# A change to a kernel

A Trainium2 kernel in raw Bass. Each change is traced through the code before it is run; then its result is given, and at the end why.

## The inputs

From the reference program:

~~~python
D_MODEL = 1024
BATCH = 1
SEQ = 512
DEPTH = 2
DEC_BATCH = 8
DEC_SEQ = 4
PAST_LEN = 4096
PAGE_SIZE = 128
D_MIX = 2 * D_MODEL
D_CONV = D_MIX // 2
D_SSD = D_MIX - D_CONV
SSD_HEAD_DIM = 64
SSD_HEADS = D_SSD // SSD_HEAD_DIM
SSD_GROUPS = 2
SSD_HEADS_PER_GROUP = SSD_HEADS // SSD_GROUPS
SSD_STATE = 128
SSD_CONV = 4
SSD_CHUNK = 128
SHORT_CONV = 3
D_XBC = D_SSD + 2 * SSD_GROUPS * SSD_STATE
D_IN_PROJ = 3 * D_CONV + D_SSD + D_XBC + SSD_HEADS
D_FF = 2816
N_EXPERTS = 8
TOP_K = 2
D_FF_EXPERT = D_FF // TOP_K
N_DENSE = (DEPTH + 1) // 2
N_MOE = DEPTH // 2
EPS = 1e-6
kernel_name = 'hymba_style_shortconv_ssd_hybrid_step'
~~~

The reference program's inputs, by name, type and shape:

~~~text
x_prompt: float32 [1, 512, 1024]
x_sample: float32 [8, 4, 1024]
c_prompt: float32 [1, 1024]
c_sample: float32 [8, 1024]
state_conva: float32 [2, 8, 2, 1024]
state_convb: float32 [2, 8, 3, 1536]
state_ssm: float32 [2, 8, 16, 64, 128]
ada_w: float32 [2, 1024, 6144]
ada_b: float32 [2, 6144]
norm_pre_mix: float32 [2, 1024]
norm_post_mix: float32 [2, 1024]
norm_pre_ffn: float32 [2, 1024]
norm_post_ffn: float32 [2, 1024]
w_in: float32 [2, 1024, 5648]
w_out: float32 [2, 2048, 1024]
conva_w: float32 [2, 3, 1024]
convb_w: float32 [2, 4, 1536]
convb_b: float32 [2, 1536]
dt_bias: float32 [2, 16]
a_log: float32 [2, 16]
d_skip: float32 [2, 16]
ssd_norm: float32 [2, 1024]
ffd_w_gate: float32 [1, 1024, 2816]
ffd_w_up: float32 [1, 1024, 2816]
ffd_w_down: float32 [1, 2816, 1024]
moe_router: float32 [1, 1024, 8]
moe_w_gate: float32 [1, 8, 1024, 1408]
moe_w_up: float32 [1, 8, 1024, 1408]
moe_w_down: float32 [1, 8, 1408, 1024]
~~~

## The kernel

This version passes the check below. Parts that the changes do not touch are left out, as marked.

~~~python
from contextlib import ExitStack
import numpy as np
import concourse.bass as bass
from concourse import mybir
ALU = mybir.AluOpType
ACT = mybir.ActivationFunctionType
F32 = mybir.dt.float32
F32R = mybir.dt.float32r
AX_X = mybir.AxisListType.X
P = 128
D = 1024
KT = D // P
SEQ = 512
NB, TS = 8, 4
NS = NB * TS
T = SEQ + NS
HALF = T // 2
DEPTH = 2
HEADS, HD, NST = 16, 64, 128
GROUPS = 2
GH = HEADS // GROUPS
GT = KT // GROUPS
CH = 128
NCH = SEQ // CH
XBC = 12
FT = 11
NE = 8
NEXP = (2, NE)
CAP = P
MAXU = (2 * T + NE * (CAP - 1)) // CAP
SLAB = KT * P
SLABMAX = FT * P
# ... lines 33 to 37 left out
SUPT = 4 * SUP
EARLY, GAP = 0, 3
def columns(*fields):
    at, out = 0, {}
# ... lines 42 to 50 left out
N_XBC, N_MIX, N_GU, N_DOWN = XBC, 4 * KT, 2 * FT, KT
EP = (N_GU + N_DOWN) // 2
# ... lines 53 to 81 stand in the diff
    def step(self, ins):
        ins.then_inc(self.sem, 1)
        self.n += 1
# ... lines 85 to 90 left out
    def leave(self, outer, times):
        base, n, each = outer
        assert self.n == each, (self.n, each)
        self.base, self.n = base, n + times * each
# ... lines 95 to 101 stand in the diff
            return where.enter_context(nc.sbuf_tensor(name, shape, dt))
        def sem(name):
            return ctx.enter_context(nc.semaphore(name))
# ... lines 105 to 107 left out
        whi = sb("whi", [P, 2, SLABMAX], F32R)
        wlo = sb("wlo", [P, 2, SLABMAX], F32R)
        with ExitStack() as conditioning:
            modT = sb("modT", [P, SUPT, 32], F32, conditioning)
        tables = sb("tables", [P, 2 * SLAB])
# ... lines 113 to 126 left out
        wreg = sb("wreg", [P, 6480])
# ... lines 128 to 138 left out
            nar_hi = sb("nar_hi", [P, KT * HEADS], F32R, narrow)
            nar_lo = sb("nar_lo", [P, KT * HEADS], F32R, narrow)
        with ExitStack() as experts:
            hid_hi = sb("hid_hi", [P, FT, T], F32R, experts)
            hid_lo = sb("hid_lo", [P, FT, T], F32R, experts)
            f = sb("f", [P, KT, T], F32, experts)
        with ExitStack() as routed:
            rawr = sb("rawr", [P, RAWS, RAW_COLS], F32, routed)
            with ExitStack() as rows_out:
                htok = sb("htok", [P, NCH + 1, D], F32, rows_out)
            xu = sb("xu", [P, D], F32, routed)
            yu = sb("yu", [P, D], F32, routed)
# ... lines 151 to 156 stand in the diff
            before_c = sb("before_c", [P, NCH + 2, NE], F32, routed)
# ... lines 158 to 168 stand in the diff
        ps = ctx.enter_context(nc.psum_tensor("ps", [P, 8, 512], F32))
        def con(name):
# ... lines 171 to 175 left out
        def view(buf, at, *shape):
            v = buf[:, at:at + int(np.prod(shape))]
            if len(shape) == 2:
                v = v.rearrange("p (a b) -> p a b", a=shape[0])
            if len(shape) == 3:
                v = v.rearrange("p (a b c) -> p a b c", a=shape[0], b=shape[1])
            return v
# ... lines 183 to 186 left out
        def over(v, n):
            return v.unsqueeze(len(v.shape)).broadcast_to([*v.shape, n])
        ident, tri, ones = con("ident"), con("tri"), con("ones").to_broadcast([P, P])
# ... lines 190 to 199 left out
        S = view(xreg, 2048, GROUPS, GH * HD)
# ... lines 201 to 240 left out
        sq = view(wreg, 0, KT, T)
        rstd = view(wreg, KT * T, T)
# ... lines 243 to 259 stand in the diff
            return ring[:, g % RING, 0:kn * ns * P].rearrange("p (k s c) -> p k s c", k=kn, s=ns)
        pr = view(tables, 1024, 5, NE)
# ... lines 262 to 265 left out
        PRIME = 2
        params_in, x_in = sem("params_in"), sem("x_in")
        raw_landed = [sem("raw_landed0"), sem("raw_landed1")]
        hi_split = sem("hi_split")
        lo_split = sem("lo_split")
        slabs_used = sem("slabs_used")
# ... lines 272 to 278 left out
        x_ready = sem("x_ready")
        act_steps, dve_steps = sem("act_steps"), sem("dve_steps")
        narhi_ready, nar_ready, nar_done, nar_taken = (sem("narhi_ready"), sem("nar_ready"), sem("nar_done"),
                                                       sem("nar_taken"))
# ... lines 283 to 300 left out
        y_out, staged, units_free = sem("y_out"), sem("staged"), sem("units_free")
# ... lines 302 to 318 stand in the diff
                                                     sem("smp_taken"))
        FIRST, USES = [], []
        pair = 0
        for L in range(DEPTH):
# ... lines 323 to 342 left out
        LAST_ORDER = (NCH, *range(NCH))
        @block.sync
        def _(sp):
# ... lines 346 to 354 left out
            for L in range(DEPTH):
                first = FIRST[L]
# ... lines 357 to 362 left out
                def expert(u, e):
                    with sp.Fori(0, FT) as j:
                        load_pair(u * EP + j + first["exp"], lambda s: w_gu0[e, j * 2 + s], SLAB)
                    with sp.Fori(0, N_DOWN // 2) as j:
                        load_pair(u * EP + j + (FT + first["exp"]), lambda s: w_dn0[e, j * 2 + s], SLABMAX)
                if L == 0:
# ... lines 369 to 402 stand in the diff
                    sp.dma_start(y_rows[n], yu[:, :]).then_inc(y_last, 16)
# ... lines 404 to 410 stand in the diff
            def ada_load(M, ks):
                for k in ks:
                    to, landed, _ = ada_slot(M, k)
                    if M != EARLY:
                        pool.wait_ge(ada_used, KT * M + k - ADA_RING + 1)
                    pool.dma_start(to.rearrange("p (n c) -> p n c", n=SUP),
                                   w_ada[SUP * M:SUP * (M + 1), k].rearrange("n p c -> p n c")).then_inc(landed, 16)
            ada_load(EARLY, range(KT))
            for L in range(DEPTH):
# ... lines 420 to 468 left out
                if L == 0:
                    pool.wait_ge(slabs_used, FIRST[0]["outB"] * 2 + PRIME)
                    ada_load(GAP, range(KT))
                pool.wait_ge(windows_out, 64 * (L + 1))
# ... lines 473 to 509 stand in the diff
            def hi(m, s, cols, where=None):
                src, landed, value = where or (raw[:, s, :], raw_landed[s], m * 16 + 16)
                act.wait_ge(landed, value)
                act.wait_ge(slabs_used, m * 2 + (s + 1))
                nc.scalar.copy(whi[:, s, 0:cols], src[:, 0:cols]).then_inc(hi_split, 1)
            def used(m, s):
                act.wait_ge(slabs_used, m * 2 + (s + 1 + PRIME))
            def load_silu():
                st.step(nc.scalar.activation(warm[:, :], con("eps"), ACT.Silu))
                st.settle()
# ... lines 520 to 550 left out
            for L in range(DEPTH):
# ... lines 552 to 673 left out
                else:
                    for c in range(NCH + 1):
                        rows = CH if c < NCH else NS
                        act.wait_ge(tok_turned, c + 1)
                        nc.scalar.copy(htok[0:rows, c, :].rearrange("p (a b) -> p a b", a=2),
                                       ps[0:rows, 2 * (c % 2):2 * (c % 2) + 2, :]).then_inc(rows_ready, 1)
                        if c == 0:
                            act.wait_ge(router_x, 1)
# ... lines 682 to 688 stand in the diff
                    def gate(u, c):
                        n = min(2, FT - 2 * c) * CAP
                        act.wait_ge(grp_used, u * NGRP + (RING + min(2 * c + 2, NGRP)))
                        act.wait_ge(made, u * NCHUNK + (c + NCHUNK - 1))
# ... lines 693 to 695 left out
                    def hid_upper(u, c):
                        n = min(2, FT - 2 * c) * CAP
                        act.wait_ge(hid_turned, u * NCHUNK + (c + 3))
                        nc.scalar.copy(hid_r_hi[:, 2 * c:2 * c + n // CAP, :].rearrange("p j t -> p (j t)"),
                                       ps[:, 6 + c % 2, 0:n]).then_inc(hidr_hi, 1)
                    def rows_upper(value):
                        act.wait_ge(xu_turned, value)
                        nc.scalar.copy(hu_hi[:, :, :].rearrange("p (a k) t -> p a (k t)", a=2), ps[:, 4:6, :]
# ... lines 704 to 722 stand in the diff
                            if g % 2 == 1 and g < 2 * NCHUNK:
                                gate(u, g // 2)
                            if g in TURN_AFTER:
# ... lines 726 to 731 stand in the diff
                    act.wait_ge(grp_used, n * NGRP + 4)
                    nc.scalar.copy(yu[:, SEQ:D], ps[:, 3, :]).then_inc(y_end, 1)
                    def square(i):
                        c = LAST_ORDER[i]
                        rows = CH if c < NCH else NS
                        act.wait_ge(y_summed, i + 1)
                        nc.scalar.activation(y_got_tile(0, c)[0:rows], y_got_tile(1, c)[0:rows], ACT.Square,
# ... lines 739 to 745 stand in the diff
                            square(i - 1)
# ... lines 747 to 752 left out
                    for i, c in enumerate(LAST_ORDER):
                        rows = CH if c < NCH else NS
# ... lines 755 to 763 left out
        def _(dve):
# ... lines 765 to 773 left out
            def link(ins):
                st.step(ins)
                st.settle()
            def coefficients(L, gain, which, one):
                m = mod[:, L, which * KT:(which + 1) * KT, :]
                if one:
                    link(v.tensor_scalar(coef[:, :, :], m, 1.0, None, ALU.add))
                    link(v.tensor_tensor(coef[:, :, :], coef[:, :, :], over(prm(L, gain), NM), ALU.mult))
                else:
                    link(v.tensor_tensor(coef[:, :, :], m, over(prm(L, gain), NM), ALU.mult))
            def by_seq(v4):
                return v4.rearrange("p k (b t) -> p k b t", b=NB)
# ... lines 786 to 831 left out
            def convolve(weights, taps, i, windows, tails, bias, before):
# ... lines 833 to 838 left out
                for j in range(taps):
# ... lines 840 to 844 left out
                    else:
                        st.settle()
                        st.step(v.scalar_tensor_tensor(acc[:, 0:SEQ], a_p, w, acc[:, 0:SEQ], ALU.mult, ALU.add))
                        last = v.scalar_tensor_tensor(seqs(acc[:, SEQ:T]), a_s, w, seqs(acc[:, SEQ:T]), ALU.mult,
# ... lines 849 to 871 left out
            for L in range(DEPTH):
# ... lines 873 to 1043 left out
                if L == 0:
                    ada_take(GAP)
# ... lines 1046 to 1051 stand in the diff
                    link(v.tensor_copy(pr[0:NS, NCH, :], ps[0:NS, 7, 32:40]))
                    link(v.tensor_reduce(pm, pr, axis=AX_X, op=ALU.max))
                    v.tensor_tensor(pr, pr, over(pm, NE), ALU.subtract).then_inc(router_x, 1)
# ... lines 1055 to 1079 left out
                    for c in range(NCH + 1):
                        link(v.tensor_tensor(before_c[:, c + 1, :], before_c[:, c, :],
# ... lines 1082 to 1087 stand in the diff
                    link(v.tensor_tensor(cmp[:, 0], before, n_units[:, :].unsqueeze(1).broadcast_to([P, NE, NE]),
# ... lines 1089 to 1095 left out
                    link(v.tensor_scalar(place[:, :, :], place[:, :, :], -1.0, None, ALU.add))
                    st.step(v.tensor_reduce(slot[:, 0, :], place[:, :, :], axis=AX_X, op=ALU.max))
# ... lines 1098 to 1104 stand in the diff
                    link(v.tensor_reduce(of_unit[:, :], is_past[:, :, :], axis=AX_X, op=ALU.add))
# ... lines 1106 to 1111 stand in the diff
                    link(v.tensor_tensor(own8[:, :, :], comb[:, :, :], own8[:, :, :], ALU.subtract))
                    st.step(v.tensor_reduce(wtok[:, 1, :], own8[:, :, :], axis=AX_X, op=ALU.add))
# ... lines 1114 to 1134 left out
                        m0, tiles = e * EP + first["exp"], e * FT
# ... lines 1136 to 1149 left out
                else:
                    def split_group(u, g):
                        dve.wait_ge(grp_rounded, u * NGRP + (g + 1))
                        v.tensor_tensor(ring_group(wlr, g).rearrange("p k s c -> p s k c"), raw_group(g),
                                        ring_group(whr, g).bitcast(F32).rearrange("p k s c -> p s k c"), ALU.subtract
                                        ).then_inc(grp_split, 1)
# ... lines 1156 to 1163 left out
                    def hid_rest(u, c):
                        n = min(2, FT - 2 * c) * CAP
                        dve.wait_ge(hidr_hi, u * NCHUNK + (c + 1))
                        v.tensor_tensor(hid_r_lo[:, 2 * c:2 * c + n // CAP, :].rearrange("p j t -> p (j t)"),
                                        ps[:, 6 + c % 2, 0:n],
                                        hid_r_hi[:, 2 * c:2 * c + n // CAP, :].rearrange("p j t -> p (j t)").bitcast(F32),
                                        ALU.subtract).then_inc(hidr_lo, 1)
                    def rows_rest(value):
                        dve.wait_ge(hu_hi_ready, value)
                        v.tensor_tensor(hu_lo[:, :, :].rearrange("p (a k) t -> p a (k t)", a=2), ps[:, 4:6, :],
                                        hu_hi[:, :, :].rearrange("p (a k) t -> p a (k t)", a=2).bitcast(F32), ALU.subtract
                                        ).then_inc(hu_lo_ready, 1)
# ... lines 1176 to 1199 stand in the diff
                    dve.wait_ge(rs_ready, 1)
                    def normed(i):
                        c = LAST_ORDER[i]
                        v.tensor_scalar(y_got_tile(1, c), y_got_tile(1, c), ssq[:, c:c + 1], None, ALU.mult
# ... lines 1204 to 1214 stand in the diff
                                               ALU.mult, ALU.add).then_inc(x_ready, 1)
        @block.tensor
# ... lines 1217 to 1233 stand in the diff
                    pe.wait_ge(ada_out, M - 1 if M % 3 == 2 else M)
                for k in ks:
                    at, landed, value = ada_slot(M, k)
                    pe.wait_ge(landed, value)
                    for r in range(SUP):
                        ins = mm(ps[32 * r:32 * r + 32, mod_bank(M), :].rearrange("p (t c) -> p t c", t=SUPT),
# ... lines 1240 to 1242 left out
            def sums_of(L, idx, src, ks, base):
                to = sums(idx)
                for n, k in enumerate(ks):
                    pe.wait_ge(sq_ready, 5 * KT * L + base + n + 1)
                    for half in range(2):
                        ins = mm(to[:, half, :], ones, src(k)[:, half * HALF:(half + 1) * HALF], start=(n == 0),
# ... lines 1249 to 1272 left out
            for L in range(DEPTH):
# ... lines 1274 to 1382 left out
                for c in range(NCH + 1):
                    rows = CH if c < NCH else NS
                    if c >= 2:
                        pe.wait_ge(rows_ready, c - 1)
                    for k in range(KT):
                        ins = nc.tensor.transpose(
                            ps[0:rows, 2 * (c % 2) + k // 4, (k % 4) * P:(k % 4 + 1) * P],
                            sq[:, k, c * CH:(c + 1) * CH] if c < NCH else smp[:, k, :], ident)
                    ins.then_inc(tok_turned, 1)
                pe.wait_ge(chosen, 1)
                rank_p = rank[:, 0:NCH, :].rearrange("p c e -> p (c e)")
                mm(ps[:, 7, 64:96], tri, rank_p, start=True, stop=True)
                mm(ps[0:NS, 7, 96:104], tri[0:NS, 0:NS], rank[0:NS, NCH, :], start=True, stop=True)
# ... lines 1396 to 1403 stand in the diff
                    ins.then_inc(xu_turned, 1)
                def bank_free(u, chunk):
                    if chunk < 2:
                        pe.wait_ge(made, u * NCHUNK + (chunk + 5))
                    elif chunk < 4:
                        pe.wait_ge(y_taken, u * 2 + (chunk - 1))
                    else:
                        pe.wait_ge(made, u * NCHUNK + (chunk - 4 + NCHUNK + 1))
                def group(u, g):
# ... lines 1413 to 1419 stand in the diff
                        a_hi, a_lo, last = hu_hi, hu_lo, KT - 1
                        if g == 0:
                            pe.wait_ge(hu_lo_ready, u + 1)
                    else:
                        a_hi, a_lo, last = hid_r_hi, hid_r_lo, FT - 1
                        pe.wait_ge(hidr_lo, u * NCHUNK + ((k0 + kn - 1) // 2 + 3))
# ... lines 1426 to 1428 left out
                    to = ps[:, chunk % 4, 0:ns * P]
                    for kk in range(kn):
                        k = k0 + kk
                        for m, (a, w) in enumerate(((a_hi, w_hi), (a_hi, w_lo), (a_lo, w_hi))):
                            ins = mm(to, a[:, k, :], w[:, kk].rearrange("p s c -> p (s c)"), start=(k + m == 0),
                                     stop=(k == last and m == 2))
                    ins.then_inc(grp_used, 1)
                def turn_hidden(u, c):
                    pe.wait_ge(made, u * NCHUNK + (NCHUNK + c + 1))
                    pe.wait_ge(hidr_lo, u * NCHUNK + (c + 1))
                    for j in range(min(2, FT - 2 * c)):
                        ins = nc.tensor.transpose(ps[:, 6 + c % 2, j * P:(j + 1) * P], hidf[:, c % 2, j * P:(j + 1) * P],
                                                  ident)
# ... lines 1442 to 1458 stand in the diff
                    return nc.tensor.transpose(to, y_got_tile(1, c)[0:rows, k * P:(k + 1) * P], ident[0:rows, 0:rows])
                pe.wait_ge(y_end, 2)
                for i, c in enumerate(LAST_ORDER):
                    pe.wait_ge(y_normed_v if i % 2 else y_normed, i // 2 + 1)
                    for k in range(KT):
                        if (i, k) == (1, KT - 1):
                            pe.wait_ge(smp_taken, 1)
                        ins = turn_y(c, k)
# ... lines 1467 to 1485 left out
    for L in range(DEPTH):
# ... lines 1487 to 1531 left out
        "w_dn1": tiles(a["moe_w_down"][0]),
# ... lines 1533 to 1552 left out
~~~

## The check

Each version is built for the chip and then run in the instruction-level simulator with its race detector on. The run must end, and the outputs must be finite and agree with the reference within bounds. A version can fail by a data race, a semaphore race, a deadlock, NaN or inf, wrong values, a read of memory that it has not written, or a refusal by the build. The simulator fills memory that was never written with NaN and refuses most reads of bytes that still belong to an earlier tile. The race detector takes semaphore waits and drains, with what follows from them, as order. Queue order serves between TensorE's matmuls and transposes, except in the row-tile case below; on another engine it does not order a compute instruction's write after an earlier compute instruction's read, whatever the distance. It also counts as data races, when nothing orders them, two engines on one PSUM bank and 32-partition quadrant, reads included; two matmuls from different row tiles of one tiling mode into one bank and quadrant; and two Pool instructions in which different Q7 cores both read or both write the same 16 partitions, the cores being counted from each operand's start partition. A wait on an engine's compute instruction covers its earlier compute instructions. Most reads of SBUF or PSUM bytes last written under another tensor's name are refused, padding included.

## Change 1, to the kernel above

~~~diff
--- before.py
+++ after.py
@@ -53,29 +53,37 @@
 LAYER_PAIRS = (N_XBC + N_MIX + 2 * KT) // 2 + NEXP[0] * EP
 RAWS, RING = 3, 4
 RAW_COLS, RING_COLS = 4 * SLAB, 4 * 4 * P
+HALF_CHUNK, D0, D1, REST = 5, 6, 7, 8
+LOADS = (0, 1, 2, 3, 4, HALF_CHUNK, REST, D0, D1)
+BUFFER = {0: 0, 1: 1, 2: 2, 3: 0, 4: 1, HALF_CHUNK: RAWS, REST: 2, D0: 0, D1: 1}
+NTH = {0: 0, 3: 1, D0: 2, 1: 0, 4: 1, D1: 2, 2: 0, REST: 1, HALF_CHUNK: 0}
+PER_UNIT = (3, 3, 2, 1)
 def group_table():
     out = []
-    for c in range(5):
+    for c in range(HALF_CHUNK):
         out += [(c, c, 0, 4, 0, 4), (c, c, 4, 4, 0, 4)]
-    out += [(5, 5, 0, 4, 0, 2), (5, 5, 4, 4, 0, 2)]
-    for c in (6, 7):
+    out += [(HALF_CHUNK, HALF_CHUNK, 0, 4, 0, 2), (HALF_CHUNK, HALF_CHUNK, 4, 4, 0, 2)]
+    for c in (D0, D1):
         out += [(c, c, 0, 3, 0, 4), (c, c, 3, 3, 0, 4), (c, c, 6, 2, 0, 4)]
-    out += [(6, 8, KT, FT - KT, 0, 4), (7, 8, KT, FT - KT, 4, 4)]
+    out += [(D0, REST, KT, FT - KT, 0, 4), (D1, REST, KT, FT - KT, 4, 4)]
     return out
 GROUPS_OF = group_table()
 NGRP = len(GROUPS_OF)
-NSLOT, NCHUNK = 9, 6
-ON_POOL = (6, 9)
+NCHUNK = 6
+ON_POOL = (10, 11)
 N_POOL = len(ON_POOL)
 N_DVE = NGRP - N_POOL
-TURN_AFTER = {4: 0, 6: 1, 8: 2, 10: 3, 12: 4, 15: 5}
-TOKENS_AFTER = 13
-assert NGRP % RING == 0 and NSLOT % RAWS == 0
+TURN_AFTER = {4: 0, 6: 1, 8: 2, 10: 3, 12: 4, 13: 5}
+TOKENS_AFTER = 14
+assert NGRP % RING == 0
 def split_count(g):
     on_pool = sum(p <= g for p in ON_POOL)
     return g + 1 - on_pool, on_pool
-def last_group(slot):
-    return max(g for g, t in enumerate(GROUPS_OF) if t[1] == slot)
+def last_group(load):
+    return max(g for g, t in enumerate(GROUPS_OF) if t[1] == load)
+def before_load(load):
+    same = [x for x in LOADS if BUFFER[x] == BUFFER[load]]
+    return same[NTH[load] - 1], NTH[load] == 0
 class Tally:
     def __init__(self, sem, engine):
         self.sem, self.engine, self.base, self.n = sem, engine, 0, 0
@@ -95,7 +103,7 @@
 def hybrid_decoder(nc, xT, cT, pack, const, count, w_router, s_conva, s_convb, s_ssm, w_ada, w_xbc, w_mix, w_out, w_gu0, w_dn0, w_gu1,
                    w_dn1, yT, o_ap, o_bp, o_sp, o_as, o_bs, o_ss):
     x_spill = nc.dram_tensor("x_spill", [P, KT * T], F32).ap()
-    h_rows = nc.dram_tensor("h_rows", [MAXU + 1, CAP, D], F32).ap()
+    h_rows = nc.dram_tensor("h_rows", [T, D], F32).ap()
     y_rows = nc.dram_tensor("y_rows", [MAXU + 1, CAP, D], F32).ap()
     with ExitStack() as ctx:
         def sb(name, shape, dt=F32, where=ctx):
@@ -151,6 +159,9 @@
             hid_r_hi = sb("hid_r_hi", [P, FT, CAP], F32R, routed)
             hid_r_lo = sb("hid_r_lo", [P, FT, CAP], F32R, routed)
             sb("beside_htok", [P, (NCH + 1) * D - 2 * D - 2 * FT * CAP], F32, routed)
+            token_id = sb("token_id", [P, NCH + 1], F32, routed)
+            row_of = sb("row_of", [P, MAXU + 1], mybir.dt.int32, routed)
+            row_now = sb("row_now", [P, 1], mybir.dt.int32, routed)
             hu_hi = sb("hu_hi", [P, KT, CAP], F32R, routed)
             hu_lo = sb("hu_lo", [P, KT, CAP], F32R, routed)
             place = sb("place", [P, NCH + 1, NE], F32, routed)
@@ -158,11 +169,11 @@
             n_units = sb("n_units", [P, NE], F32, routed)
             end_unit = sb("end_unit", [P, NE], F32, routed)
             is_past = sb("is_past", [P, MAXU + 1, NE], F32, routed)
+            first_of = sb("first_of", [P, MAXU + 1], F32, routed)
             of_unit = sb("of_unit", [P, MAXU + 1], F32, routed)
             own8 = sb("own8", [P, NCH + 1, NE], F32, routed)
             slot = sb("slot", [P, 2, NCH + 1], F32, routed)
             wtok = sb("wtok", [P, 2, NCH + 1], F32, routed)
-            h_row = sb("h_row", [P, 2, NCH + 1], mybir.dt.int32, routed)
             y_row = sb("y_row", [P, 2, NCH + 1], mybir.dt.int32, routed)
             units = sb("units", [P, MAXU + 2], mybir.dt.int32, routed)
             ssq = sb("ssq", [P, NCH + 1], F32, routed)
@@ -243,17 +254,28 @@
         ta = view(wreg, KT * T + T, T)
         tb = view(wreg, KT * T + 2 * T, T)
         smp = view(wreg, KT * T + 3 * T, KT, NS)
-        sg = view(wreg, 0, 2, 2 * CAP)
-        hidf = view(wreg, 4 * CAP, 2, 2 * CAP)
+        sg = view(wreg, 5 * D, 2, 2 * CAP)
+        hidf = view(wreg, 5 * D + 4 * CAP, 2, 2 * CAP)
         zeros = view(tables, SUPT * 32, D)
         iota = view(tables, D + 1024 - CAP, CAP)
+        in_place = view(wreg, 0, 2 * (NCH + 1), CAP)
+        past = view(wreg, 2 * (NCH + 1) * CAP, 2 * (NCH + 1), MAXU + 1)
+        in_unit = view(wreg, 2 * (NCH + 1) * CAP + 2 * (NCH + 1) * (MAXU + 1), 2 * (NCH + 1), MAXU)
+        unit_no = view(wreg, 4 * (NCH + 1) * CAP, 2 * (NCH + 1))
+        cmp_row = view(tables, 1152, CAP)
+        raw_half = view(tables, 0, 2 * SLAB)
+        smp_out = view(tables, 0, KT, NS)
         def y_got_tile(s, c):
-            at = (s * (NCH + 1) + c) * D
-            return rawr[:, at // RAW_COLS, at % RAW_COLS:at % RAW_COLS + D]
+            if s:
+                return view(wreg, c * D, D)
+            return rawr[:, c // 4, c % 4 * D:c % 4 * D + D]
+        def raw_load(load, ns, width):
+            to = raw_half if load == HALF_CHUNK else rawr[:, BUFFER[load], :]
+            return to[:, 0:ns * width].rearrange("p (n c) -> p n c", n=ns)
         def raw_group(g):
             _, at, k0, kn, s0, ns = GROUPS_OF[g]
-            width, first_k = (SLAB, 0) if at < NSLOT - 1 else ((FT - KT) * P, KT)
-            v = rawr[:, at % RAWS, 0:(s0 + ns) * width].rearrange("p (s w) -> p s w", w=width)
+            width, first_k = ((FT - KT) * P, KT) if at == REST else (SLAB, 0)
+            v = raw_load(at, s0 + ns, width)
             return v[:, s0:s0 + ns, (k0 - first_k) * P:(k0 - first_k + kn) * P].rearrange("p s (k c) -> p s k c", c=P)
         def ring_group(ring, g):
             _, _, _, kn, _, ns = GROUPS_OF[g]
@@ -302,17 +324,19 @@
         zero_made, zero_out = sem("zero_made"), sem("zero_out")
         iota_in, chosen, counted, table_ready = sem("iota_in"), sem("chosen"), sem("counted"), sem("table_ready")
         tok_turned, tok_taken = sem("tok_turned"), sem("tok_taken")
-        rows_ready, rows_out = sem("rows_ready"), sem("rows_out")
-        slot_in = [sem("slot_in%d" % q) for q in range(RAWS)]
+        rows_ready = sem("rows_ready")
+        slot_in = [sem("slot_in%d" % q) for q in range(RAWS + 1)]
+        fetch_now, load_now = sem("fetch_now"), sem("load_now")
+        h_out, row_ready, row_made, row_copied, n_ready = (sem("h_out"), sem("row_ready"), sem("row_made"),
+                                                           sem("row_copied"), sem("n_ready"))
         grp_rounded, grp_split, grp_split_p, grp_used = (sem("grp_rounded"), sem("grp_split"), sem("grp_split_p"),
                                                          sem("grp_used"))
-        pool_seen = sem("pool_seen")
         gated, made, hid_turned = sem("gated"), sem("made"), sem("hid_turned")
         hidr_hi, hidr_lo = sem("hidr_hi"), sem("hidr_lo")
-        xu_first, xu_in, xu_turned, hu_hi_ready, hu_lo_ready = (sem("xu_first"), sem("xu_in"), sem("xu_turned"), sem("hu_hi_ready"),
+        xu_in, xu_turned, hu_hi_ready, hu_lo_ready = (sem("xu_in"), sem("xu_turned"), sem("hu_hi_ready"),
                                                       sem("hu_lo_ready"))
         y_taken, y_stored, y_end, y_last = sem("y_taken"), sem("y_stored"), sem("y_end"), sem("y_last")
-        y_got = [sem("y_got%d" % c) for c in range(NCH + 1)]
+        y_got = [[sem("y_got%d_%d" % (s, c)) for c in range(NCH + 1)] for s in range(2)]
         y_scaled, y_summed, ssq_ready, rs_ready = (sem("y_scaled"), sem("y_summed"), sem("ssq_ready"),
                                                    sem("rs_ready"))
         y_normed, y_normed_v, y_turned, smp_taken = (sem("y_normed"), sem("y_normed_v"), sem("y_turned"),
@@ -369,34 +393,43 @@
                     with sp.Fori(0, NEXP[0]) as e:
                         expert(e, e)
                 else:
+                    def load(u, e, i, first=False):
+                        from_load, of_last = before_load(i)
+                        on_dve, on_pool = split_count(last_group(from_load))
+                        if first:
+                            pass
+                        elif i == HALF_CHUNK:
+                            sp.wait_ge(grp_split_p, u * N_POOL + on_pool)
+                        else:
+                            sp.wait_ge(grp_split, u * N_DVE + (on_dve if of_last else on_dve + N_DVE))
+                            if i == D0:
+                                sp.sem_inc(load_now, 1)
+                        if i < HALF_CHUNK:
+                            src = w_gu1[e, 4 * i:4 * i + 4]
+                        elif i == HALF_CHUNK:
+                            src = w_gu1[e, 4 * i:4 * i + 2]
+                        elif i == REST:
+                            src = w_dn1[e, 0:KT, :, SLAB:SLABMAX]
+                        else:
+                            src = w_dn1[e, 4 * (i - D0):4 * (i - D0) + 4, :, 0:SLAB]
+                        sp.dma_start(raw_load(i, src.shape[0], src.shape[2]), src.rearrange("n p c -> p n c")
+                                     ).then_inc(slot_in[BUFFER[i]], 16)
+                    sp.wait_ge(x_ready, (2 * L + 1) * KT)
+                    for i in LOADS[:RAWS]:
+                        load(0, 0, i, True)
+                    for c in range(NCH + 1):
+                        rows = CH if c < NCH else NS
+                        sp.wait_ge(rows_ready, c + 1)
+                        sp.dma_start(h_rows[c * CH:c * CH + rows, :], htok[0:rows, c, :]).then_inc(h_out, 16)
+                    for i in LOADS[RAWS:]:
+                        load(0, 0, i)
                     sp.wait_ge(table_ready, 1)
-                    n = sp.value_load(units[0:1, 0:1], min_val=1, max_val=MAXU)
-                    with sp.Fori(0, n) as u:
+                    n = sp.value_load(units[0:1, 0:1], min_val=2, max_val=MAXU)
+                    with sp.Fori(1, n) as u:
                         e = sp.value_load(units[0:1, bass.ds(u + 1, 1)], min_val=0, max_val=NE - 1)
-                        for r in range(NSLOT):
-                            on_dve, on_pool = split_count(last_group((r - RAWS) % NSLOT))
-                            if r < RAWS:
-                                sp.wait_ge(grp_split, u * N_DVE + on_dve)
-                            else:
-                                if on_pool > split_count(last_group(r - RAWS - 1) if r > RAWS else -1)[1]:
-                                    sp.wait_ge(grp_split_p, u * N_POOL + on_pool)
-                                    sp.sem_inc(pool_seen, 1)
-                                sp.wait_ge(grp_split, u * N_DVE + (on_dve + N_DVE))
-                            if r < 5:
-                                src = w_gu1[e, 4 * r:4 * r + 4]
-                            elif r == 5:
-                                src = w_gu1[e, 4 * r:4 * r + 2]
-                            elif r < NSLOT - 1:
-                                src = w_dn1[e, 4 * (r - 6):4 * (r - 6) + 4, :, 0:SLAB]
-                            else:
-                                src = w_dn1[e, 0:KT, :, SLAB:SLABMAX]
-                            ns, width = src.shape[0], src.shape[2]
-                            sp.dma_start(rawr[:, r % RAWS, 0:ns * width].rearrange("p (n c) -> p n c", n=ns),
-                                         src.rearrange("n p c -> p n c")).then_inc(slot_in[r % RAWS], 16)
-                            if r == 2:
-                                sp.wait_ge(xu_turned, u + 1)
-                                sp.dma_start(xu[:, :], h_rows[u + 1]).then_inc(xu_in, 16)
-                            if r == 4:
+                        for i in LOADS:
+                            load(u, e, i)
+                            if i == 3:
                                 sp.wait_ge(y_taken, u * 2 + 2)
                                 sp.dma_start(y_rows[u], yu[:, :]).then_inc(y_stored, 16)
                     sp.wait_ge(y_end, 2)
@@ -404,7 +437,6 @@
             for k in range(0, KT, 2):
                 sp.wait_ge(x_ready, (DEPTH * 2 - 1) * KT + k + 2)
                 sp.dma_start(yT[:, k * T:(k + 2) * T], xreg[:, k * T:(k + 2) * T]).then_inc(y_out, 16)
-            sp.wait_ge(xu_in, 16)
             sp.wait_ge(y_out, 16 * (KT // 2))
         @block.gpsimd
         def _(pool):
@@ -473,37 +505,50 @@
                 if L == 0:
                     nc.gpsimd.memset(zeros, 0.0).then_inc(zero_made, 1)
                     pool.wait_ge(zero_made, 1)
-                    for rows_of in (h_rows, y_rows):
-                        pool.dma_start(rows_of.rearrange("n p d -> p n d"),
-                                       zeros.unsqueeze(1).broadcast_to([P, MAXU + 1, D])).then_inc(zero_out, 16)
                     pool.dma_start(iota, count).then_inc(iota_in, 16)
-                    pool.wait_ge(zero_out, 32)
+                    for i in range(MAXU + 1):
+                        pool.wait_ge(slabs_used, (FIRST[0]["exp"] + i) * 2 + PRIME)
+                        pool.dma_start(y_rows[i], zeros).then_inc(zero_out, 16)
+                    pool.wait_ge(zero_out, 16 * (MAXU + 1))
                     continue
-                pool.wait_ge(chosen, 2)
-                for c in range(NCH + 1):
-                    rows = CH if c < NCH else NS
-                    pool.wait_ge(rows_ready, c + 1)
-                    for s in range(2):
-                        nc.gpsimd.indirect_dma_start(
-                            h_rows.rearrange("n p d -> (n p) d"), bass.IndirectOffsetOnAxis(ap=h_row[0:rows, s, c:c + 1], axis=0),
-                            htok[0:rows, c, :], None).then_inc(rows_out, 16)
-                pool.wait_ge(rows_out, 16 * 2 * (NCH + 1))
-                pool.dma_start(xu[:, :], h_rows[0]).then_inc(xu_first, 16)
-                pool.wait_ge(table_ready, 1)
-                n = pool.value_load(units[0:1, 0:1], min_val=1, max_val=MAXU)
-                with pool.Fori(0, n) as u:
+                def fetch_rows(value, column):
+                    pool.wait_ge(xu_turned, value)
+                    nc.gpsimd.tensor_copy(row_now[:, :], column).then_inc(row_copied, 1)
+                    pool.wait_ge(row_copied, value + 1)
+                    pool.sem_inc(fetch_now, 1)
+                    nc.gpsimd.indirect_dma_start(xu[:, :], None, h_rows,
+                                                 bass.IndirectOffsetOnAxis(ap=row_now[:, 0:1], axis=0)).then_inc(xu_in, 16)
+                def split_on_pool(u):
                     for g in ON_POOL:
                         pool.wait_ge(grp_rounded, u * NGRP + (g + 1))
                         nc.gpsimd.tensor_tensor(ring_group(wlr, g).rearrange("p k s c -> p s k c"), raw_group(g),
                                                 ring_group(whr, g).bitcast(F32).rearrange("p k s c -> p s k c"),
                                                 ALU.subtract).then_inc(grp_split_p, 1)
+                def fetch_results(s, c):
+                    rows = CH if c < NCH else NS
+                    nc.gpsimd.indirect_dma_start(
+                        y_got_tile(s, c)[0:rows], None, y_rows.rearrange("n p d -> (n p) d"),
+                        bass.IndirectOffsetOnAxis(ap=y_row[0:rows, s, c:c + 1], axis=0)).then_inc(y_got[s][c], 16)
+                pool.wait_ge(h_out, 16 * (NCH + 1))
+                pool.wait_ge(row_ready, 1)
+                nc.gpsimd.tensor_copy(row_now[:, :], row_of[:, 0:1]).then_inc(row_copied, 1)
+                pool.wait_ge(row_copied, 1)
+                nc.gpsimd.indirect_dma_start(xu[:, :], None, h_rows,
+                                             bass.IndirectOffsetOnAxis(ap=row_now[:, 0:1], axis=0)).then_inc(xu_in, 16)
+                fetch_rows(1, row_of[:, 1:2])
+                pool.wait_ge(table_ready, 1)
+                n = pool.value_load(units[0:1, 0:1], min_val=2, max_val=MAXU)
+                split_on_pool(0)
+                with pool.Fori(1, n) as u:
+                    fetch_rows(u + 1, row_of[:, bass.ds(u + 1, 1)])
+                    split_on_pool(u)
+                pool.wait_ge(y_stored, n * 16 + 16)
+                pool.sem_inc(fetch_now, 1)
+                for c in LAST_ORDER:
+                    fetch_results(1, c)
                 pool.wait_ge(y_last, 16)
                 for c in LAST_ORDER:
-                    rows = CH if c < NCH else NS
-                    for s in range(2):
-                        nc.gpsimd.indirect_dma_start(
-                            y_got_tile(s, c)[0:rows], None, y_rows.rearrange("n p d -> (n p) d"),
-                            bass.IndirectOffsetOnAxis(ap=y_row[0:rows, s, c:c + 1], axis=0)).then_inc(y_got[c], 16)
+                    fetch_results(0, c)
         @block.scalar
         def _(act):
             st = Tally(act_steps, act)
@@ -682,7 +727,8 @@
                             nc.scalar.activation(pr, pr, ACT.Exp).then_inc(router_e, 1)
                     def round_group(u, g):
                         at = GROUPS_OF[g][1]
-                        act.wait_ge(slot_in[at % RAWS], u * (16 * NSLOT // RAWS) + 16 * (at // RAWS + 1))
+                        q = BUFFER[at]
+                        act.wait_ge(slot_in[q], u * (16 * PER_UNIT[q]) + 16 * (NTH[at] + 1))
                         act.wait_ge(grp_used, u * NGRP + (g + 1))
                         nc.scalar.copy(ring_group(whr, g).rearrange("p k s c -> p s k c"), raw_group(g)
                                        ).then_inc(grp_rounded, 1)
@@ -704,19 +750,7 @@
                                        ).then_inc(hu_hi_ready, 1)
                     def take_y(half):
                         nc.scalar.copy(yu[:, half * SEQ:(half + 1) * SEQ], ps[:, 2 + half, :]).then_inc(y_taken, 1)
-                    act.wait_ge(table_ready, 1)
-                    n = act.value_load(units[0:1, 0:1], min_val=1, max_val=MAXU)
-                    load_silu()
-                    rows_upper(1)
-                    with act.Fori(0, n) as u:
-                        for g in range(3):
-                            round_group(u, g)
-                        act.wait_ge(y_stored, u * 16 + 16)
-                        act.wait_ge(grp_used, u * NGRP + 3)
-                        take_y(0)
-                        round_group(u, 3)
-                        act.wait_ge(grp_used, u * NGRP + 4)
-                        take_y(1)
+                    def body(u):
                         for g in range(NGRP):
                             if g + RING < NGRP:
                                 round_group(u, g + RING)
@@ -726,6 +760,23 @@
                                 hid_upper(u, TURN_AFTER[g])
                             if g == TOKENS_AFTER + 1:
                                 rows_upper(u + 2)
+                    for g in range(RING):
+                        round_group(0, g)
+                    load_silu()
+                    rows_upper(1)
+                    body(0)
+                    act.wait_ge(table_ready, 1)
+                    n = act.value_load(units[0:1, 0:1], min_val=2, max_val=MAXU)
+                    with act.Fori(1, n) as u:
+                        for g in range(3):
+                            round_group(u, g)
+                        act.wait_ge(y_stored, u * 16 + 16)
+                        act.wait_ge(grp_used, u * NGRP + 3)
+                        take_y(0)
+                        round_group(u, 3)
+                        act.wait_ge(grp_used, u * NGRP + 4)
+                        take_y(1)
+                        body(u)
                     act.wait_ge(y_stored, n * 16 + 16)
                     act.wait_ge(grp_used, n * NGRP + 3)
                     nc.scalar.copy(yu[:, 0:SEQ], ps[:, 2, :]).then_inc(y_end, 1)
@@ -739,7 +790,7 @@
                                              accum_out=ssq[0:rows, c:c + 1]).then_inc(ssq_ready, 1)
                     for i, c in enumerate(LAST_ORDER):
                         rows = CH if c < NCH else NS
-                        act.wait_ge(y_got[c], 32)
+                        act.wait_ge(y_got[0][c], 16)
                         nc.scalar.activation(y_got_tile(0, c)[0:rows], y_got_tile(0, c)[0:rows], ACT.Copy,
                                              scale=wtok[0:rows, 0, c:c + 1]).then_inc(y_scaled, 1)
                         if i:
@@ -1046,6 +1097,12 @@
                 if L:
                     dve.wait_ge(h_ready, (2 * L + 2) * KT)
                     narrow_take(L, 1)
+                    dve.wait_ge(iota_in, 16)
+                    link(v.tensor_tensor(cmp_row, ident, iota, ALU.mult))
+                    link(v.tensor_reduce(token_id[:, 0:1], cmp_row, axis=AX_X, op=ALU.add))
+                    for c in range(1, NCH + 1):
+                        link(v.tensor_scalar(token_id[:, c:c + 1], token_id[:, 0:1], float(c * CH), None, ALU.add))
+                    link(v.tensor_scalar(first_of[:, :], iota[:, 0:MAXU + 1], float(CAP), None, ALU.mult))
                     link(v.memset(pr, 0.0))
                     dve.wait_ge(logits_done, 1)
                     st.step(v.tensor_copy(pr[:, 0:NCH, :], ps[:, 7, 0:32].rearrange("p (c e) -> p c e", c=NCH)))
@@ -1082,6 +1139,7 @@
                                              ps[:, 7, 128 + NE * c:128 + NE * (c + 1)], ALU.add))
                     total = before_c[:, NCH + 1, :]
                     link(v.tensor_scalar(n_units[:, :], total, 0.0, None, ALU.is_gt))
+                    link(v.tensor_scalar(n_units[:, 0:1], n_units[:, 0:1], 1.0, None, ALU.max))
                     for c in range(1, -(-T // CAP)):
                         link(v.tensor_scalar(end_unit[:, :], total, float(c * CAP), None, ALU.is_gt))
                         link(v.tensor_tensor(n_units[:, :], n_units[:, :], end_unit[:, :], ALU.add))
@@ -1098,7 +1156,18 @@
                     link(v.tensor_reduce(slot[:, 1, :], place[:, :, :], axis=AX_X, op=ALU.add))
                     link(v.scalar_tensor_tensor(slot[:, 1, :], slot[:, 1, :], float(NE - 2), slot[:, 0, :], ALU.add,
                                                 ALU.subtract))
-                    v.tensor_copy(h_row[:, :, :], slot[:, :, :]).then_inc(chosen, 1)
+                    ten = slot[:, :, :].rearrange("p s c -> p (s c)")
+                    link(v.tensor_tensor(past, over(ten, MAXU + 1),
+                                         first_of[:, :].unsqueeze(1).broadcast_to([P, 2 * (NCH + 1), MAXU + 1]), ALU.is_ge))
+                    st.step(v.tensor_tensor(in_unit, past[:, :, 0:MAXU], past[:, :, 1:MAXU + 1], ALU.subtract))
+                    link(v.tensor_reduce(unit_no, past[:, :, 1:MAXU + 1], axis=AX_X, op=ALU.add))
+                    for s in range(2):
+                        of_s = in_unit[:, s * (NCH + 1):(s + 1) * (NCH + 1), :]
+                        st.step(v.tensor_tensor(of_s, of_s, over(token_id[:, :], MAXU), ALU.mult))
+                    link(v.scalar_tensor_tensor(unit_no, unit_no, -float(CAP), ten, ALU.mult, ALU.add))
+                    link(v.tensor_tensor(in_place, iota.unsqueeze(1).broadcast_to([P, 2 * (NCH + 1), CAP]),
+                                         over(unit_no, CAP), ALU.is_equal))
+                    v.memset(row_of[:, :], 0).then_inc(row_made, 1)
                     link(v.tensor_tensor(end_unit[:, :], end_unit[:, :], n_units[:, :], ALU.add))
                     link(v.tensor_tensor(is_past[:, :, :], end_unit[:, :].unsqueeze(1).broadcast_to([P, MAXU + 1, NE]),
                                          over(iota[:, 0:MAXU + 1], NE), ALU.is_gt))
@@ -1106,6 +1175,8 @@
                     link(v.tensor_scalar(of_unit[:, :], of_unit[:, :], -1.0, float(NE), ALU.mult, ALU.add))
                     st.step(v.tensor_copy(units[:, 0:1], end_unit[:, NE - 1:NE]))
                     v.tensor_copy(units[:, 1:MAXU + 2], of_unit[:, :]).then_inc(table_ready, 1)
+                    dve.wait_ge(row_made, 2)
+                    v.tensor_copy(row_of[:, 0:MAXU], ps[:, 7, 256:256 + MAXU]).then_inc(row_ready, 1)
                     link(v.tensor_tensor(own8[:, :, :], place[:, :, :], over(slot[:, 0, :], NE), ALU.is_equal))
                     link(v.tensor_tensor(own8[:, :, :], own8[:, :, :], comb[:, :, :], ALU.mult))
                     link(v.tensor_reduce(wtok[:, 0, :], own8[:, :, :], axis=AX_X, op=ALU.add))
@@ -1176,24 +1247,34 @@
                     dve.sem_inc(grp_split, N_DVE)
                     dve.sem_inc(made, NCHUNK)
                     dve.sem_inc(hidr_lo, 2)
-                    dve.sem_inc(y_stored, 16)
-                    dve.wait_ge(table_ready, 1)
-                    n = dve.value_load(units[0:1, 0:1], min_val=1, max_val=MAXU)
-                    coefficients(L, "post_ffn", 5, False)
-                    rows_rest(1)
-                    with dve.Fori(0, n) as u:
-                        for g in range(-RING, NGRP):
-                            if 0 <= g + RING < NGRP and g + RING not in ON_POOL:
+                    dve.sem_inc(y_stored, 32)
+                    dve.sem_inc(y_taken, 2)
+                    dve.sem_inc(grp_split_p, N_POOL)
+                    def body(u):
+                        for g in range(NGRP):
+                            if g + RING < NGRP and g + RING not in ON_POOL:
                                 split_group(u, g + RING)
-                            if g % 2 == 1 and 0 < g < 2 * NCHUNK:
+                            if g % 2 == 1 and g < 2 * NCHUNK:
                                 make_hidden(u, g // 2)
                             if g in TURN_AFTER:
                                 hid_rest(u, TURN_AFTER[g])
                             if g == TOKENS_AFTER + 1:
                                 rows_rest(u + 2)
+                    for g in range(RING):
+                        split_group(0, g)
+                    rows_rest(1)
+                    body(0)
+                    coefficients(L, "post_ffn", 5, False)
+                    dve.wait_ge(table_ready, 1)
+                    n = dve.value_load(units[0:1, 0:1], min_val=2, max_val=MAXU)
+                    with dve.Fori(1, n) as u:
+                        for g in range(RING):
+                            split_group(u, g)
+                        body(u)
                     for i, c in enumerate(LAST_ORDER):
                         rows = CH if c < NCH else NS
                         dve.wait_ge(y_scaled, i + 1)
+                        dve.wait_ge(y_got[1][c], 16)
                         v.scalar_tensor_tensor(y_got_tile(1, c)[0:rows], y_got_tile(1, c)[0:rows],
                                                wtok[0:rows, 1, c:c + 1], y_got_tile(0, c)[0:rows], ALU.mult, ALU.add
                                                ).then_inc(y_summed, 1)
@@ -1204,11 +1285,11 @@
                                         ).then_inc(y_normed_v, 1)
                     normed(1)
                     dve.wait_ge(y_turned, 1)
-                    v.tensor_tensor(by_seq(smp), by_seq(ps[:, 0, 0:KT * NS].rearrange("p (k t) -> p k t", k=KT)),
+                    v.tensor_tensor(by_seq(smp_out), by_seq(ps[:, 0, 0:KT * NS].rearrange("p (k t) -> p k t", k=KT)),
                                     over(coef[:, :, 1:NM], TS), ALU.mult).then_inc(smp_taken, 1)
                     normed(3)
                     dve.wait_ge(smp_taken, 1)
-                    link(v.tensor_tensor(x[:, :, SEQ:T], smp, x[:, :, SEQ:T], ALU.add))
+                    link(v.tensor_tensor(x[:, :, SEQ:T], smp_out, x[:, :, SEQ:T], ALU.add))
                     for k in range(KT):
                         dve.wait_ge(y_turned, k + 2)
                         v.scalar_tensor_tensor(x[:, k, 0:SEQ], ps[:, (k + 1) % KT, :], coef[:, k, 0:1], x[:, k, 0:SEQ],
@@ -1217,17 +1298,22 @@
         def _(pe):
             mm = nc.tensor.matmul
             def slab(m, s, kt, a_hi, a_lo, tile=None):
-                pe.wait_ge(lo_split, m * 2 + (s + 1 + PRIME))
+                pe.wait_ge(hi_split, m * 2 + (s + 1))
                 pe.wait_ge(taken[s], m + 1)
                 n = 0
                 for k in range(kt):
                     if tile:
                         pe.wait_ge(tile[0], tile[1] + k + 1)
-                    for w, a in ((whi, a_hi), (whi, a_lo), (wlo, a_hi)):
+                    for a in (a_hi, a_lo):
                         for half in range(2):
-                            ins = mm(ps[:, 2 * s + half, 0:HALF], w[:, s, k * P:(k + 1) * P],
-                                     a[:, k, half * HALF:(half + 1) * HALF], start=(n < 2), stop=(n >= 6 * kt - 2))
+                            mm(ps[:, 2 * s + half, 0:HALF], whi[:, s, k * P:(k + 1) * P],
+                               a[:, k, half * HALF:(half + 1) * HALF], start=(n < 2), stop=False)
                             n += 1
+                pe.wait_ge(lo_split, m * 2 + (s + 1 + PRIME))
+                for k in range(kt):
+                    for half in range(2):
+                        ins = mm(ps[:, 2 * s + half, 0:HALF], wlo[:, s, k * P:(k + 1) * P],
+                                 a_hi[:, k, half * HALF:(half + 1) * HALF], start=False, stop=(k == kt - 1))
                 ins.then_inc(slabs_used, 1)
             def ada_pieces(M, ks):
                 if M and 0 in ks:
@@ -1396,8 +1482,15 @@
                 mm(ps[:, 7, 128:160], ones, rank_p, start=True, stop=True)
                 mm(ps[:, 7, 160:168], con("ones")[0:NS].to_broadcast([NS, P]), rank[0:NS, NCH, :], start=True, stop=True
                    ).then_inc(counted, 1)
-                def turn_rows(landed, value):
-                    pe.wait_ge(landed, value)
+                pe.wait_ge(row_made, 1)
+                for j in range(2 * (NCH + 1)):
+                    c = j % (NCH + 1)
+                    rows = CH if c < NCH else NS
+                    ins = mm(ps[:, 7, 256:256 + MAXU], in_place[0:rows, j, :], in_unit[0:rows, j, :], start=(j == 0),
+                             stop=(j == 2 * NCH + 1))
+                ins.then_inc(row_made, 1)
+                def turn_rows(value):
+                    pe.wait_ge(xu_in, value)
                     for k in range(KT):
                         ins = nc.tensor.transpose(ps[:, 4 + k // 4, (k % 4) * P:(k % 4 + 1) * P],
                                                   xu[:, k * P:(k + 1) * P], ident)
@@ -1413,7 +1506,7 @@
                     chunk, _, k0, kn, _, ns = GROUPS_OF[g]
                     on_dve, on_pool = split_count(g)
                     if g in ON_POOL:
-                        pe.wait_ge(grp_split_p, u * N_POOL + on_pool)
+                        pe.wait_ge(grp_split_p, u * N_POOL + (on_pool + N_POOL))
                     else:
                         pe.wait_ge(grp_split, u * N_DVE + (on_dve + N_DVE))
                     if chunk < NCHUNK:
@@ -1442,17 +1535,20 @@
                     ins.then_inc(hid_turned, 1)
                 pe.sem_inc(grp_used, RING)
                 pe.sem_inc(hid_turned, 2)
-                turn_rows(xu_first, 16)
-                pe.wait_ge(table_ready, 1)
-                n = pe.value_load(units[0:1, 0:1], min_val=1, max_val=MAXU)
-                with pe.Fori(0, n) as u:
+                turn_rows(16)
+                def body(u):
                     for g in range(NGRP):
                         group(u, g)
                         if g in TURN_AFTER:
                             turn_hidden(u, TURN_AFTER[g])
                         if g == TOKENS_AFTER:
                             pe.wait_ge(hu_lo_ready, u + 1)
-                            turn_rows(xu_in, u * 16 + 16)
+                            turn_rows(u * 16 + 32)
+                body(0)
+                pe.wait_ge(table_ready, 1)
+                n = pe.value_load(units[0:1, 0:1], min_val=2, max_val=MAXU)
+                with pe.Fori(1, n) as u:
+                    body(u)
                 def turn_y(c, k):
                     rows = CH if c < NCH else NS
                     to = ps[:, (k + 1) % KT, c * CH:(c + 1) * CH] if c < NCH else ps[:, 0, k * NS:(k + 1) * NS]
~~~

### Trace

**1. Inventory, in diff order.**
- Load table: 9 loads over buffers 0-2 plus `raw_half`; `ON_POOL` (10, 11); turns moved to 12 and 13; `NSLOT` gone.
- `h_rows` becomes `[T, D]`. New tiles `token_id`, `row_of`, `row_now`, `first_of`; `h_row` gone.
- Views: `sg`/`hidf` at wreg 5120+, `in_place`, `past`, `in_unit`, `unit_no`; `cmp_row`, `raw_half`, `smp_out` in `tables`; y tile 1 in wreg.
- Semaphores: `h_out`, `row_*`, `fetch_now`, `load_now`, fourth `slot_in`, ten `y_got`.
- SP: unit 0 loads before the table, Fori from 1. Pool: row gathers, early `fetch_results(1, c)`, spaced zero stores.
- ACT, DVE, PE: `body(0)` peeled. DVE computes the token table; PE sums it in bank 7, columns 256:272.
- `slab`: whi products before the `lo_split` wait.

**2. Load counts.** Groups 0-9 are chunks 0-4, 10-11 the half chunk, 12-14 D0, 15-17 D1, 18-19 REST. NGRP=20, N_DVE=18. Buffer 0 takes 0, 3, D0; buffer 1 takes 1, 4, D1; buffer 2 takes 2, REST. `PER_UNIT` (3, 3, 2, 1) and `NTH` agree.
Load 3 at u=0 waits `grp_split` 2+18=20, so groups 0 and 1 are split after the prime of 18. REST waits 24, D0 26, D1 28. At u=1, load 0 waits 18+13=31, which is D0's last group 14 of unit 0. Load 2 waits 36, group 19. Each split follows ACT's rounding, so both readers are covered.

**3. Half chunk.** It waits `grp_split_p` >= 2u+2. At u=0 only the DVE prime of 2 can meet it, because Pool's increments need this load. At u=1 it waits 4, Pool's two from unit 0. PE waits 2u+3 and 2u+4. No mixed increment appears.

**4. Does this load overwrite live `tables`?** It covers 0..2047, with `pr`, `cmp_row` and `iota` (1920..2047). The prime is a sequencer increment and says nothing about unfinished engine work. The printed `iota` readers (`in_place`, `is_past`) are all inside `link`, which settles, and the `comb` products likewise. The prime follows them. Zero stores are awaited by Pool at 16*17. Whether hidden views extend past column 1152 into `cmp_row` is not printed.

**5. wreg bytes.** `in_place` 0..1279, `past` 1280..1449, `in_unit` 1450..1609, `unit_no` 2560..2569. These lie over `sq`, which PE transposes. PE issues the transposes before `counted`, and matmuls complete in program order; DVE reads the counts first. `sg` 5120..5631 and `hidf` 5632..6143 overlap `smp`, transposed earlier too. Tile 1 of the results takes 0..5119 and misses both.

**6. Token table.** MAXU=(1088+1016)//128=16. `past` has columns 0..16, adjacent differences give one-hot units, and subtracting 128*unit gives the place. PE sums ten products into 16 columns, j=0 starting and j=9 stopping; only 32 rows are read for c=4. Unused places give token 0, a written row. Forced unit for expert 0: seven others with at least one pair each give at most 15, total 16, in range.
`row_made`: memset makes 1, PE waits 1 and makes 2, DVE waits 2. Column 16 stays 0 from the memset.

**7. Bank 7.** DVE's earlier reads precede `row_made`. Could `turn_hidden(0, 1)` write it while DVE copies `row_of`? It waits `made` >= 8, which needs real `make_hidden` instructions after that copy; the prime gives only 6. Banks 0-3, read by ACT into htok, are safe since PE passes `xu_in`, which follows `h_out` 80 and all five `rows_ready`.

**8. Row gathers.** Pool waits `h_out` 80 before writing `xu` over htok's bytes. First gather gives `xu_in` 16. `fetch_rows(1, ...)` waits `xu_turned` 1 and `row_copied` 2, giving 32; PE at u=0, g=14 waits 32. At u=1 it waits 2 and 3, and PE waits 48. The last trip waits 16(n+1), matching n+1 gathers. Rewriting `row_now` follows `xu_turned`, hence the earlier gather's completion. `row_now` is filled under its own semaphore.

**9. Order and deadlock.** Turns 4 and 5 follow groups 12 and 13. Group 14 needs `hidr_lo` 6, chunk 3 with the prime of 2; group 18 needs 8, chunk 5. `turn_hidden(0, 5)` needs `made` 12 from g=11 and `hidr_lo` 6. ACT rounds group 16 after group 12, which precedes turn 4. Pool's table wait precedes group 10 but depends on nothing in `body(0)`. No cycle closes.

**10. Results.** `y_stored` is primed 32, `y_taken` 2. At u=1 ACT waits 32; SP waits 4, then stores `y_rows[1]`; at u=2 ACT waits 48. At the end 32+16(n-1)=16n+16, as waited. In unit 0 the chunk 2 and 3 waits are 1 and 2, met by the prime.
Pool's early `fetch_results(1, c)` can overlap the store of `y_rows[n]`. Does it read those rows? `slot[:, 0]` is the maximum and slot 1 the smaller, so slot 1 lies in an earlier expert and never in the last unit. The actual rows are disjoint. A detector taking the whole table would object, but the printed rules speak of accesses to the same memory.
Slot 0 waits `y_last`; rawr readers are then finished. DVE waits `y_got[1][c]` and `y_scaled`.

**11. Early raw loads.** SP writes rawr after `x_ready` 24, while the router still uses its narrow weights. rawr is 49152 bytes at the start of a region shared with `narrow`; where `nar_hi` and `nar_lo` lie depends on lines left out. A fault cannot be shown from printed lines.

**12. `slab`.** whi readiness needs `hi_split` m*2+s+1, matching ACT's one increment per slab if unprimed. The first two matmuls start the halves, the last wlo pair stops them. `a_lo` formerly had DVE's `lo_split` ahead of it; now `tile` or the callers' waits must cover it. Those callers are left out.

**13. Legality and tail.** Pool's operands are SBUF, and the half chunk fits exactly at 2048 columns. REST spans 8*384=3072 columns of 4096. `smp_out` is written after `y_turned`, beyond the final raw reads. SBUF growth is small.

**14. Weighing.** No printed line yields a certain fault. The riskiest new access is the slot 1 gather beside the last store, closed by the maximum in `slot[:, 0, :]`. The hidden `narrow` layout and the weaker `slab` wait remain as risks. The forecast is a pass.

Verdict before the run: it passes the check (chance of passing: 69 in 100).

### Result

The version failed with a data race.

~~~text
RaceCondition: Single-core race (core 0)
WRITE(nar_hi) without proper synchronization with prior op WRITE(rawr) that updates slot_in0 to 16, but this WRITE only waited on slot_in0 >= 0. The prior op is SDMA packets on HWDGE queue of SP (qSPDynamicHW) engines 0,1,2,3,4,5,6,7,8,9,10,11,12,13,14,15 (#185 on engine 0).
Prior Instruction I-339 :  SP DMACopy wait:S[x_ready]>=24 out=[dt.float32@rawr_set:[[12288, 128], [1024, 4], [1, 1024]]] in=[dt.float32@w_gu1_set:[[1024, 128], [131072, 4], [1, 1024]]] queue=qSPDynamicHW mode=Copy oob_is_err=True cce_op=AluOpType.bypass single_packet=False ant_dge_precooked=True  update:S[slot_in0]+=16
Current Instruction I-2273 : ACT TensorCopy out=[dt.float32r@nar_hi_set:[[128, 128], [1, 64]]] in=[dt.float32@router_set:[[64, 128], [1, 64]]]  update:S[narhi_ready]++1
~~~

## Trying a fix

Step 11 names it: I-339, load 0, writes `rawr` after `x_ready` 24, while I-2273 still writes the router's `nar_hi` over those bytes, with `slot_in0` waited only to 0. SP needs a wait past the router's matmuls; `router_x` 1 also covers DVE's earlier work.

~~~diff
--- before.py
+++ after.py
@@ -416,4 +416,5 @@
                                      ).then_inc(slot_in[BUFFER[i]], 16)
                     sp.wait_ge(x_ready, (2 * L + 1) * KT)
+                    sp.wait_ge(router_x, 1)
                     for i in LOADS[:RAWS]:
                         load(0, 0, i, True)
~~~

DVE signals `router_x` after `logits_done`, which very likely follows every PE read of `nar_hi` and `nar_lo`, so all three first loads come later. The signal needs none of these loads, and no count or space changes. A hidden fault could remain in `slab`'s left-out callers or in the slot 1 gathers beside the last store of `y_rows`. A pass is likely. Chance of passing: 77 in 100.

The patched version passed the check.

The pass confirms that the added `router_x` wait closes the reported race without a deadlock; the patched version was not run on a chip. It cures the fault by real order. It gives up the overlap of the first three loads with router preparation. That `logits_done` follows every read of `nar_hi` and `nar_lo` rests on left-out PE lines. A wait on `logits_done` at the same place might do, but no run tested it.

## Why change 1 failed

The deciding rule comes from the message: a write by a DMA on SP's queue and an engine's write to shared bytes need a wait between them. Before the change, SP's `table_ready` wait stood before every `rawr` load, and DVE signals it after `narrow_take` and `logits_done`.

A chip is exposed too. By the Trainium skill's DMA page, a completion semaphore is what shows that a transfer has landed, and ACT waits for none here. Router values can replace expert weights, or the load can destroy router weights before their matmul. No chip was run.

The trace in hindsight. Step 11 reached the right pair: "SP writes rawr after `x_ready` 24, while the router still uses its narrow weights." It then stopped because the narrow layout was left out, and step 14 forecast a pass at 69.

It never listed what the `sp.wait_ge(table_ready, 1)` ahead of the old loads had protected. The indentation of the printed stacks suggests that `narrow`, `experts` and `routed` are siblings, and `rawr` came first in `routed` with 3·4096·4=49152 bytes. The exact offset of `nar_hi` is not printed, but an overlap was likely, and no printed line orders the accesses. The absence of any closing line should have ruled the forecast.

Step 13's "SBUF growth is small" addressed space only, not which older names share those bytes. Step 14 kept the narrow layout as a mere risk and named the slot 1 gather as riskier; the patched version passed with that gather unchanged.

Three smaller slips did not decide the result. Step 4 lists only `in_place` and `is_past` as printed readers of `iota`; the lines that write `cmp_row` and `first_of` read it too, and they also go through `link`. Step 1 says that turns moved to 12 and 13, but turn 4 already stood after group 12 and only turn 5 moved, from 15 to 13. Step 5 says that `sg` and `hidf` overlap `smp`, but `smp` starts at column 5984, so only `hidf` does; `sg` at 5120..5631 lies over `ta` and `tb`, whose readers the step did not check.

To carry over. When a DMA is hoisted above a wait, list every earlier user of its destination bytes, including tiles of sibling allocation stacks, and find the wait that now orders each one. If the removed wait was the only printed order, treat a shared region as a likely race.
